# A change to a kernel

A Trainium2 kernel in raw Bass. Each change is traced through the code before it is run; then its result is given, and at the end why.

## The inputs

From the reference program:

~~~python
D_MODEL = 1024
BATCH = 1
SEQ = 512
DEPTH = 2
N_MIXERS = 2
HEAD_DIM = 64
ROPE_THETA = 10000.0
NORM_EPS = 1e-6
Q_BLOCK = 128
NSA_Q_HEADS = D_MODEL // HEAD_DIM
NSA_KV_HEADS = 4
NSA_GROUP = NSA_Q_HEADS // NSA_KV_HEADS
CMP_BLOCK = 32
CMP_STRIDE = 16
CMP_HIDDEN = 4 * HEAD_DIM
SEL_BLOCK = 64
SEL_TOPK = 8
SEL_Q_CHUNK = 32
NSA_WINDOW = 512
NSA_IN = NSA_Q_HEADS * HEAD_DIM + 6 * NSA_KV_HEADS * HEAD_DIM + 3 * NSA_Q_HEADS
SWA_Q_HEADS = D_MODEL // HEAD_DIM
SWA_KV_HEADS = 2
SWA_GROUP = SWA_Q_HEADS // SWA_KV_HEADS
SWA_WINDOW = 128
SWA_IN = SWA_Q_HEADS * HEAD_DIM + 2 * SWA_KV_HEADS * HEAD_DIM
MLP_HIDDEN = 4 * D_MODEL
DEPTH_2 = 1
N_MEM = 256
MIX_WIDTH = D_MODEL
POOL_WIDTH = MIX_WIDTH // 2
POOL_GROUPS = 4
POOL_GROUP_DIM = POOL_WIDTH // POOL_GROUPS
POOL_WINDOWS = (2, 4, 8, 16)
GLA_VALUE_WIDTH = MIX_WIDTH - POOL_WIDTH
GLA_KEY_WIDTH = GLA_VALUE_WIDTH // 2
GLA_HEADS = 4
GLA_DK = GLA_KEY_WIDTH // GLA_HEADS
GLA_DV = GLA_VALUE_WIDTH // GLA_HEADS
def setup_inputs(seed=0):
    out = dict(first_inputs(seed))
    for name, value in second_inputs(seed + 1).items():
        if name != "x":
            out[name + "_2"] = value
    return out
def setup_inputs(seed=0):
    import zlib
    import numpy as np
    out = dict(_drawn_inputs(seed))
    spreads = {}
    factors = {'nsa_phi_b1': 8.0,
     'nsa_phi_b2': 4.213,
     'swa_sinks': 4.701,
     'norm_mix_w_2': 2.809,
     'pool_scale_2': 6.114,
     'gk_b_2': 5.683,
     'gla_norm_w_2': 7.009,
     'norm_xattn_w_2': 8.0,
     'norm_mem_w_2': 8.0,
     'norm_ffn_w_2': 3.079,
     'ffn_conv_b_2': 26.8}
    for name, (base, spread) in spreads.items():
        noise = np.random.default_rng([zlib.crc32(name.encode()), seed]).standard_normal(out[name].shape)
        drawn = base * np.exp(spread * noise) if base else spread * noise
        out[name] = __import__('jax').numpy.asarray(drawn.astype(out[name].dtype))
    for name, factor in factors.items():
        out[name] = (out[name] * factor).astype(out[name].dtype)
    return out
~~~

## The kernel

This version passes the check below. Parts that the changes do not touch are left out, as marked.

~~~python
from contextlib import ExitStack
import concourse.bass as bass
import numpy as np
from concourse import mybir
F32 = mybir.dt.float32
F32R = mybir.dt.float32r
I32 = mybir.dt.int32
ALU = mybir.AluOpType
ACT = mybir.ActivationFunctionType
X = mybir.AxisListType.X
P = 128
D = 1024
S = 512
DC = D // P
SC = S // P
HD = 64
HEADS = D // HD
GROUPS = 4
NCMP = (S - 32) // 16 + 1
# ... lines 20 to 23 left out
RING = 4
# ... lines 25 to 33 left out
FF_GROUPS = (8, 8, 6)
# ... lines 35 to 39 left out
FIRST = {}
_n = 0
for _name, _count in STAGES:
    FIRST[_name] = _n
# ... lines 44 to 62 left out
def place_of_units():
    n = {name: FIRST[name] for name, _ in STAGES}
    of = list(range(UNITS))
# ... lines 66 to 72 stand in the diff
    stage("ffn", ((0, 16), (32, 8), (16, 16), (52, 8), (40, 12), (60, 8)))
    assert sorted(of) == list(range(UNITS))
    return of
PLACE = place_of_units()
class Plan:
    def __init__(self, name, before=None):
        self.name, self.nsa = name, name == "nsa"
        self.blocks, self.turns, self.copies = BLOCKS[name], TURNS[name], COPIES[name]
        self.works = [(g, kind, j) for g in range(GROUPS) for kind, j in ORDER[name]]
# ... lines 82 to 85 left out
        scores, exps, turned = (0, 0, 0) if before is None else before.ends
        copied = dict(act=0, dve=0) if before is None else dict(before.copied)
        self.t_bank = 3 if self.nsa else 4
        self.scored, self.expd, self.turn, self.copy = [], [], [], []
        self.s_free, self.t_free, self.nth = [], [], []
        last_s, last_t, n = {}, {}, self.nth0
        for w, (g, kind, j) in enumerate(self.works):
# ... lines 93 to 122 left out
        self.after, self.values = {}, []
        for w, (g, kind, j) in enumerate(self.works):
# ... lines 125 to 140 left out
        g, kind, j = self.works[w]
# ... lines 142 to 146 left out
    def work_of(self, g, kind, j):
        return self.works.index((g, kind, j))
# ... lines 149 to 156 left out
PLAN_NSA = Plan("nsa")
PLAN_SWA = Plan("swa", PLAN_NSA)
LAG = 2
ROTS = (8, 8, 4, 4, 4, 4, 8, 4, 4, 4, 4)
def rot_count(index):
    return 16 * sum(ROTS[i] for i in range(index % 2, index + 1, 2))
class Count:
    def __init__(self, sem, start=0):
        self.sem, self.base, self.turn, self.per, self.inner = sem, start, None, 0, 0
    def add(self, n=1):
# ... lines 167 to 190 left out
def build(nc, src, out):
    ctx = ExitStack()
    sb0 = (nc.sbuf_base + 63) // 64 * 64
    def at(name, kib, shape, dt=F32):
        return nc.alloc_sbuf_tensor_at(name, shape, dt, offset=sb0 + int(kib * KB))
    def sem(name):
        return ctx.enter_context(nc.semaphore(name))
    def scratch(name, shape):
        return nc.dram_tensor(name, shape, F32, kind="Internal").ap()
    ps = ctx.enter_context(nc.psum_tensor("ps", [P, 8, S], F32))
    x = at("x", 0, [P, DC, S])
    ah = at("ah", 16, [P, DC, S], F32R)
    al = at("al", 32, [P, DC, S], F32R)
    y = at("y", 48, [P, DC, S])
    raw = at("raw", 64, [P, RING, DC, P])
    wh = at("wh", 80, [P, RING, DC, P], F32R)
    wl = at("wl", 96, [P, RING, DC, P], F32R)
# ... lines 208 to 213 left out
    cond = at("cond", k1 + 0.375, [P, DC])
# ... lines 215 to 219 left out
    w0 = k1 + 2.5
    assert w0 + 68 <= 207.75, w0
    def small(name):
        a, b = COL[name]
        return sm[:, a:b]
    hh = at("hh", w0, [P, DC, S], F32R)
    hl = at("hl", w0 + 16, [P, DC, S], F32R)
    ada_mlp = at("ada_mlp", w0 + 32, [P, RING, 1024])
    acc_mlp = at("acc_mlp", w0 + 48, [P, 2, 1024])
    sqs = tt[:, 2]
# ... lines 230 to 243 stand in the diff
    kc_l = at("kc_l", w0 + 63, [P, 4, 32], F32R)
    vc_f = at("vc_f", w0 + 63.5, [P, 4, HD])
    gates = at("gates", w0 + 64.5, [P, SC, P])
# ... lines 247 to 291 left out
    xq = at("xq", w0 + 40, [P, DC, S])
# ... lines 293 to 299 left out
    lo_done = sem("lo_done")
    unit_used = sem("unit_used")
    evac = sem("evac")
# ... lines 303 to 309 left out
    adb_in = [sem(f"adb_in{i}") for i in range(2)]
    adb_used = sem("adb_used")
    adc_in = [sem(f"adc_in{i}") for i in range(RING)]
    adc_used = sem("adc_used")
    ada_sum = sem("ada_sum")
# ... lines 315 to 334 left out
    rot_kept = [sem(f"rot_kept{i}") for i in range(2)]
    kc_made = sem("kc_made")
    kc_kept = sem("kc_kept")
    vc_kept = sem("vc_kept")
# ... lines 339 to 344 stand in the diff
    comp_kept = sem("comp_kept")
    gate_made = sem("gate_made")
# ... lines 347 to 351 left out
    sc_made = sem("sc_made")
# ... lines 353 to 364 left out
    pv_made = sem("pv_made")
    o_high = sem("o_high")
    o_split = sem("o_split")
# ... lines 368 to 406 left out
    ROUND = 1.5 * 2 ** 23
    PI_IN = float(np.nextafter(np.float32(np.pi), np.float32(0)))
# ... lines 409 to 419 stand in the diff
    def small_at(name):
        return lambda c: small(name)[:, c:c + 1]
# ... lines 422 to 425 left out
    def pt_free(eng, plan, n):
        if n - plan.nth0 >= 4:
            eng.wait_ge(pv_made, plan.after_work(n - 4)[1])
        elif not plan.nsa:
            for index in (9, 10):
                eng.wait_ge(rot_kept[index % 2], rot_count(index))
# ... lines 432 to 434 left out
    def _(sp):
        sp.dma_start(sm[:], src["small"]).then_inc(small_in, 16)
        sp.dma_start(pos_i[:], src["pos"]).then_inc(small_in, 16)
        def units(a, b):
            for u in range(a, b):
                if u >= RING:
                    sp.wait_ge(lo_done, u - (RING - 1))
                sp.dma_start(raw[:, u % RING].rearrange("p k m -> p (k m)"), src["units"][PLACE[u]]).then_inc(raw_in[u % RING], 16)
        def load_q(plan, g, j):
            sp.dma_start(qs[:, j].bitcast(F32), qscr[4 * g + j]).then_inc(q_in[j], 16)
        def load_k(plan, g, branch):
            to = plan.k_slot(g, branch)
            sp.dma_start(ks[:, to].bitcast(F32), kscr[branch, g].rearrange("h p t -> p h t")).then_inc(k_in[to], 16)
        def next_loads(plan, g):
            branches = (0, 1) if plan.nsa else (0,)
            for pair in range(2):
                for j in (2 * pair, 2 * pair + 1):
                    sp.wait_ge(sc_made, plan.scored[plan.work_of(g, branches[-1], j)][-1])
                    load_q(plan, g + 1, j)
                    if not plan.nsa and j == 0:
                        load_k(plan, g + 1, 0)
                    if plan.nsa and j == 1:
                        sp.wait_ge(sc_made, plan.scored[plan.work_of(g, 0, 3)][-1])
                        load_k(plan, g + 1, 0)
            if plan.nsa:
                load_k(plan, g + 1, 1)
        def ada_load_in(n):
            if n >= 2:
                sp.wait_ge(adb_used, n - 1)
            sp.dma_start(ada_in2[:, n % 2], src["ada"][16 + n]).then_inc(adb_in[n % 2], 16)
        def ada_load_mlp(n):
            if n >= RING:
                sp.wait_ge(adc_used, n - RING + 1)
            sp.dma_start(ada_mlp[:, n % RING], src["ada"][16 + ADA_NSA + n]).then_inc(adc_in[n % RING], 16)
        for n in range(16):
            if n >= RING:
                sp.wait_ge(ada_first, n - RING + 1)
            sp.dma_start(ada0[:, n % RING], src["ada"][n]).then_inc(ada_in[n % RING], 16)
            if n == RING - 1:
                sp.dma_start(x[:], src["xT"]).then_inc(x_in, 16)
        sp.wait_ge(trig_made, 2)
        sp.dma_start(trscr, ang[:, 4:6]).then_inc(trig_kept, 16)
        units(0, RING)
        sp.wait_ge(trig_kept, 16)
# ... lines 479 to 494 stand in the diff
        for j in range(4):
            load_q(PLAN_NSA, 0, j)
        load_k(PLAN_NSA, 0, 1)
        units(FIRST["nsa_out"], FIRST["nsa_out"] + RING)
        sp.wait_ge(comp_kept, 16 * 5)
        sp.wait_ge(vb_clear, 1)
# ... lines 501 to 514 stand in the diff
        sp.wait_ge(rot_kept[0], rot_count(6))
        load_k(PLAN_SWA, 0, 0)
        sp.wait_ge(rot_kept[1], rot_count(7))
        for j in range(4):
            load_q(PLAN_SWA, 0, j)
        units(FIRST["swa_out"], FIRST["swa_out"] + RING)
        for g in range(GROUPS - 1):
            sp.wait_ge(rot_kept[(8 + g) % 2], rot_count(8 + g))
            next_loads(PLAN_SWA, g)
        units(FIRST["swa_out"] + RING, FIRST["xq"] + RING)
        sp.wait_ge(evac, BANKS_MIX_OUT)
        sp.dma_start(me[:], src["memT"]).then_inc(x_in, 16)
        units(FIRST["xq"] + RING, UNITS)
        for c in range(0, DC, 2):
            sp.wait_ge(out_ready, c + 2)
            sp.dma_start(out[:, c:c + 2], ah_f[:, c:c + 2]).then_inc(out_kept, 16)
        sp.wait_ge(out_kept, 16 * DC // 2)
    @block.gpsimd
    def _(pool):
        def low(u, slot):
            pool.wait_ge(hi_done, u + 1)
            nc.gpsimd.tensor_tensor(wl[:, slot], raw[:, slot], wh[:, slot].bitcast(F32), ALU.subtract).then_inc(lo_done, 1)
# ... lines 537 to 575 left out
    def _(pe):
        done = [0]
# ... lines 578 to 580 left out
        def products(out_ap, slot, high, low, k0=0, ks=DC, first=True, last=True, ready=None):
            for k in range(ks):
                if ready is not None:
                    pe.wait_ge(ready[0], ready[1] + k + 1)
                nc.tensor.matmul(out_ap, wh[:, slot, k], high[:, k0 + k], start=first and k == 0, stop=False)
                nc.tensor.matmul(out_ap, wl[:, slot, k], high[:, k0 + k], start=False, stop=False)
                mm = nc.tensor.matmul(out_ap, wh[:, slot, k], low[:, k0 + k], start=False, stop=last and k == ks - 1)
            return mm
        def products_t(bank, slot, high, low, tokens, ready=None):
# ... lines 590 to 599 left out
        def gemm(first, count, high, low, turned=False, tokens=S, ks=DC, ready=None):
            n0 = done[0] - first
            def one(u, slot):
                n = u + n0
                bank = (slot + n0) % RING
                bank_free(n)
                pe.wait_ge(lo_done, u + 1)
                if turned:
                    mm = products_t(bank, slot, high, low, tokens, ready)
                else:
                    mm = products(ps[:, bank, 0:tokens], slot, high, low, ks=ks, ready=ready)
                mm.then_inc(unit_used, 1)
            over_units(pe, first, first + count, one)
            done[0] += count
        def gemm_pairs(first, pairs, high, low, tokens=S):
            for u in range(first, first + 2 * pairs, 2):
                n, slot = done[0], u % RING
# ... lines 617 to 630 left out
        def quarters(bank, squares_of, start, stop, tokens=S):
# ... lines 632 to 635 left out
        def spread_out(bank, inverses, tokens=S):
            rows = tokens // 4
# ... lines 638 to 642 left out
        def root_spread(slot, tokens=S):
            pe.wait_ge(inv_made, squares[0])
            spread_out(4 + (squares[0] - 1) % 2, rs[:, slot], tokens).then_inc(spread, 1)
# ... lines 646 to 655 left out
                root_spread(1, tokens)
# ... lines 657 to 663 stand in the diff
            quarters(4 + q % 2, sqs, True, False)
            pe.wait_ge(sq_made, DC * (q + 1))
            quarters(4 + q % 2, sq[:, 1], False, True).then_inc(sq_used, DC)
            gemms_squared[0] += 1
            squares[0] += 1
            root_spread(slot)
        def ada(sums, rows):
            for m in range(8):
                mm = nc.tensor.matmul(sums[:, m:m + 1], rows[:, m * P:(m + 1) * P],
                                      small("ones")[:, 0:1], start=True, stop=True)
            mm.then_inc(ada_sum, 1)
        def attention(plan):
            pe.wait_ge(evac, done[0])
            works = plan.works
            def bank_read(of):
                if of is not None:
                    what, count = of
                    pe.wait_ge(cmp_read if what == "cmp" else p_made, count)
            def bank_copied(of):
                if of is not None:
                    engine, count = of
                    pe.wait_ge(copied(engine), count)
            def score(w):
# ... lines 687 to 701 left out
                slot = plan.k_slot(g, kind)
                pe.wait_ge(k_in[slot], plan.k_loads(g))
                for i, b, col in plan.blocks:
                    bank = plan.s_bank(w, b)
                    bank_read(plan.s_free[w][bank])
                    k0, k1 = plan.keys(i)
# ... lines 708 to 716 left out
                    mm.then_inc(sc_made, 1)
            def turn(w):
# ... lines 719 to 728 left out
                pe.wait_ge(p_scaled, n + 1)
# ... lines 730 to 735 stand in the diff
                            mm = nc.tensor.transpose(ps[:, plan.t_bank + b, col + c * P:col + (c + 1) * P],
                                                     pr[:, n % 3, at0:at0 + P], small("ident"))
                    mm.then_inc(p_turned, 1)
            def value(unit):
                g, kind, pair = unit
                bank = 6 + plan.pair_of(unit) % 2
                if kind == "cmp":
                    engine, count = plan.copy[plan.work_of(g, "cmp", 0)][2]
                    pe.wait_ge(copied(engine), count)
                    pe.wait_ge(vb_in, 64)
                    nc.tensor.matmul(ps[:, bank], vb[:, g, pair * P:(pair + 1) * P], ptc[:],
                                     start=False, stop=False).then_inc(pv_made, 1)
# ... lines 748 to 754 left out
                first = kind == 0
                if first and plan.pairs + plan.pair_of(unit) >= 2:
                    pe.wait_ge(o_split, plan.pairs + plan.pair_of(unit) - 1)
# ... lines 758 to 766 left out
                mm.then_inc(pv_made, 1)
            for t in range(len(works) + LAG + 1):
                if t < len(works):
                    score(t)
                if LAG <= t < len(works) + LAG:
# ... lines 772 to 784 stand in the diff
                    gemm(u + 4, 4, ah, al)
                elif b == 7:
                    gemm_squared(u, hh, hl, 0, ready=(hid_made, hid0 + 8 * grp), midway=sums)
# ... lines 788 to 794 left out
        for part in range(2):
            pe.wait_ge(ada_first, 8 * (part + 1))
# ... lines 797 to 827 stand in the diff
            for c in range(2):
# ... lines 829 to 837 stand in the diff
        gemm(FIRST["swa_in"], 2, ah, al, ready=(a_ready, A_READY["swa_in"]))
        gemm(FIRST["swa_in"] + 2, 1, ah, al, turned=True)
        gemm(FIRST["swa_in"] + 3, 8, ah, al)
# ... lines 841 to 846 left out
        gemm(u, 7, ah, al, ready=(a_ready, A_READY["mix_in"]))
        pe.wait_ge(evac, done[0] - 6)
# ... lines 849 to 869 left out
                mm = nc.tensor.transpose(ps[:, 4 + c, i * P:(i + 1) * P], ke[:, c, i * P:(i + 1) * P], small("ident"))
# ... lines 871 to 949 left out
        for what, grp in FFN_BLOCKS:
# ... lines 951 to 954 left out
            else:
                ready = (hid_made, 64 + sum(FF_GROUPS[:grp]))
# ... lines 957 to 962 left out
    def _(dve):
# ... lines 964 to 966 left out
        units = [0]
# ... lines 968 to 975 left out
        def rms(slot, tokens=S):
# ... lines 977 to 998 left out
        def norm(src_t, gain, shift, high, low, tokens=S, root=True):
# ... lines 1000 to 1021 left out
        def bank():
            b = banks[0] % RING
            banks[0] += 1
            units[0] += 1
            dve.wait_ge(unit_used, units[0])
            return ps[:, b]
# ... lines 1028 to 1033 left out
        def banks_loop(count, one, steps=0):
# ... lines 1035 to 1044 left out
        v.tensor_copy(ident_r[:], small("ident"))
# ... lines 1046 to 1050 left out
        for half in range(2):
# ... lines 1052 to 1059 left out
        def ada_read_out(part, sums):
            link(v.tensor_tensor(mod[:, part * 8:part * 8 + 8] if isinstance(part, int) else mod[:, bass.ds(part * 8, 8)],
                                 sums,
                                 small("ada_b")[:, bass.ds(part * 8, 8)], ALU.add))
        def ada_coef(layer, which):
            def m(p):
                return mod[:, 48 * layer + 8 * p:48 * layer + 8 * p + 8]
            def g(i):
                return small("norm_g")[:, 32 * layer + 8 * i:32 * layer + 8 * i + 8]
            gain, part = {0: (0, 1), 1: (None, 0), 2: (1, 2), 3: (2, 4), 4: (None, 3), 5: (3, 5)}[which]
            if gain is None:
                link(v.tensor_copy(coef[:, layer, which], m(part)))
            else:
                link(v.scalar_tensor_tensor(out=coef[:, layer, which], in0=m(part), scalar=1.0, in1=g(gain), op0=ALU.add,
                                            op1=ALU.mult))
# ... lines 1075 to 1090 left out
        for which in range(2):
            ada_coef(0, which)
        norm(x, coef_at(0, 0), coef_at(0, 1), ah, al, root=False)
        rots = [0]
        def rotary(to, whole=False, query=False):
# ... lines 1096 to 1106 left out
            v.tensor_tensor(to[:, 3], a, sin, ALU.mult).then_inc(evac, 1)
            v.tensor_tensor(to[:, 1], b, sin, ALU.mult)
            v.tensor_tensor(to[:, 2], b, cos, ALU.mult).then_inc(evac, 1)
            dve.wait_ge(evac, banks[0])
            v.tensor_tensor(to[:, 0], to[:, 0], to[:, 1], ALU.subtract)
            v.tensor_tensor(to[:, 2], to[:, 2], to[:, 3], ALU.add).then_inc(kc_made if whole else rot_sum, 1)
# ... lines 1113 to 1117 left out
            low, high = rot_low_of(index), rot_high_of(index).bitcast(F32)
            if query:
                op = v.scalar_tensor_tensor(out=low, in0=to[:, 0:4:2], scalar=HEAD_SCALE, in1=high,
                                            op0=ALU.mult, op1=ALU.subtract)
# ... lines 1122 to 1143 stand in the diff
                op = v.scalar_tensor_tensor(out=xb_l[kind][:, j].rearrange("p (g n) -> p g n", g=4),
                                            in0=x2[:, kind, :, 2 * j:2 * j + 16 * NCMP - 15:16],
                                            scalar=small("pe")[:, 16 * kind + j:16 * kind + j + 1],
                                            in1=xb_h[kind][:, j].bitcast(F32).rearrange("p (g n) -> p g n", g=4),
                                            op0=ALU.add, op1=ALU.subtract)
            op.then_inc(xb_made, 1)
        def attention(plan):
            works = plan.works
            def maxima(w, meanwhile):
                g, kind, j = works[w]
                if kind == "cmp":
                    meanwhile()
                    dve.wait_ge(sc_made, plan.scored[w][0])
                    if g:
                        dve.wait_ge(p_turned, plan.turn[plan.work_of(g - 1, "cmp", 0)][2])
# ... lines 1159 to 1165 left out
                for c, (i, b, col) in enumerate(plan.blocks):
                    dve.wait_ge(sc_made, plan.scored[w][plan.bank_end(c)])
                    k0, k1 = plan.keys(i)
# ... lines 1169 to 1178 left out
            def factor(w):
                g, kind, j = works[w]
                dve.wait_ge(p_made, plan.expd[w][-1])
                if kind == "cmp":
# ... lines 1183 to 1186 left out
                    v.tensor_tensor(st4[:, 3].rearrange("p (i h) -> p i h", i=SC),
                                    st4[:, 2].rearrange("p (i h) -> p i h", i=SC),
                                    gates[:, :, 12 * g:12 * g + 12:3], ALU.mult).then_inc(cmp_factor, 1)
# ... lines 1190 to 1194 left out
            def copy(w):
# ... lines 1196 to 1198 left out
                n = plan.nth[w]
                for b, (engine, cols) in enumerate(plan.copies):
# ... lines 1201 to 1206 stand in the diff
                c = plan.pair_of(unit)
                dve.wait_ge(o_high, plan.pairs + c + 1)
                v.tensor_tensor(al[:, c], ps[:, 6 + c % 2], ah[:, c].bitcast(F32), ALU.subtract).then_inc(o_split, 1)
            for t in range(len(works) + LAG + 3):
                def last():
# ... lines 1212 to 1215 left out
                else:
                    last()
                if LAG <= t < len(works) + LAG:
                    copy(t - LAG)
# ... lines 1220 to 1229 stand in the diff
                if c == 2:
                    dve.wait_ge(sq_used, DC * stds[0])
                    op = v.tensor_tensor(sqs, sq[:, 0], sq[:, 1], ALU.add)
                else:
                    dve.wait_ge(sq_added, 6 * summed[0] + c - 2)
                    op = v.tensor_tensor(sqs, sq[:, (c - 1) % 2], sqs, ALU.add)
                op.then_inc(sq_added, 1)
# ... lines 1237 to 1242 stand in the diff
                def up(c):
                    k = hid[0]
                    t = rs[:, k % 2]
                    v.tensor_scalar(t, bank(), 0.0, None, ALU.max).then_inc(evac, 1)
                    dve.wait_ge(evac, banks[0])
# ... lines 1248 to 1251 left out
                def down(c):
                    if grp == 0:
# ... lines 1254 to 1275 stand in the diff
                        for which in range(5):
                            ada_coef(1, which)
                    squared_out(lambda c: v.tensor_tensor(y[:, c], bank(), y[:, c], ALU.add))
                    continue
# ... lines 1280 to 1313 stand in the diff
        v.tensor_scalar(kc_f[0:HD, :, 0:NCMP], ps[0:HD, 4, 0:4 * NCMP].rearrange("p (g n) -> p g n", g=4),
                        small("b2k")[0:HD], None, ALU.add)
        for g in range(GROUPS):
# ... lines 1317 to 1319 left out
        v.tensor_tensor(kc_l[:], kc_f[:], kc_h[:].bitcast(F32), ALU.subtract).then_inc(comp_ready, 1)
        dve.wait_ge(gate_made, 1)
# ... lines 1322 to 1341 stand in the diff
        for _ in range(4):
            rotary(pair_s, query=True)
        attention(PLAN_SWA)
# ... lines 1345 to 1350 left out
        def out_bank(o, rows=P, cols=S, scale=None):
            b = bank()[0:rows, 0:cols]
            (v.tensor_copy(o, b) if scale is None else v.tensor_scalar(o, b, scale, None, ALU.mult)).then_inc(evac, 1)
# ... lines 1354 to 1388 left out
        def values(c):
# ... lines 1390 to 1500 left out
        for what, grp in FFN_BLOCKS:
# ... lines 1502 to 1539 left out
    def _(act):
# ... lines 1541 to 1546 left out
        one = small("ones")[:, 0:1]
# ... lines 1548 to 1550 left out
        def highs(first, last):
            def high(u, slot):
                act.wait_ge(raw_in[slot], (u // RING + 1) * 16 if isinstance(u, int) else (u - slot) * 4 + 16)
                if not isinstance(u, int) or u >= RING:
                    act.wait_ge(unit_used, u - (RING - 1))
                a.copy(wh[:, slot], raw[:, slot]).then_inc(hi_done, 1)
            over_units(act, first, min(last, UNITS), high)
# ... lines 1558 to 1572 left out
        def root(slot, tokens=S):
            act.wait_ge(sq_used, squared[0])
            rows = tokens // 4
# ... lines 1576 to 1578 left out
        def highs_of_norm(high, shift=None, tokens=S):
# ... lines 1580 to 1598 left out
        def rotated(index, made_of, grp=None, branch=0):
            r = index % 2
            act.wait_ge(rot_sum, index + 1)
            if index >= 2:
                act.wait_ge(rot_kept[r], rot_count(index - 2))
            a.activation(rot_high_of(index), made_of[:, 0:4:2], ACT.Copy,
                         scale=1.0 if grp is None else HEAD_SCALE).then_inc(rot_high, 1)
            act.wait_ge(rot_made, index + 1)
            for low_part, rot in enumerate((rot_high_of(index), rot_low_of(index))):
                for half in range(2):
                    src_ap = rot[:, half].bitcast(F32)
                    if grp is not None:
                        row = 64 * low_part + 32 * half
                        act.dma_start(qscr[4 * grp:4 * grp + 4, row:row + 32], src_ap).then_inc(rot_kept[r], 16)
                        continue
                    for twice in range(2):
                        row = 64 * twice + 32 * half
                        act.dma_start(kscr[branch, :, low_part, row:row + 32], src_ap).then_inc(rot_kept[r], 16)
        def token_highs(kind):
            act.wait_ge(x2_in[kind], 32)
            if kind:
                act.wait_ge(x2_in[0], 32)
                act.wait_ge(xb_made, 1)
            for j in range(16):
                op = a.activation(xb_h[kind][:, j].rearrange("p (g n) -> p g n", g=4),
                                  x2[:, kind, :, 2 * j:2 * j + 16 * NCMP - 15:16], ACT.Identity,
                                  bias=small("pe")[:, 16 * kind + j:16 * kind + j + 1])
            op.then_inc(xb_high, 1)
        highs(4, 6)
        act.wait_ge(kc_made, 1)
        for half in range(2):
            act.dma_start(cscr[0, :, 32 * half:32 * half + 32], pair[:, 2 * half]).then_inc(kc_kept, 16)
        highs(6, 8)
        for n in range(2):
            act.wait_ge(evac, 2 + n + 1)
            act.dma_start(cscr[1, 2 * n:2 * n + 2], vtmp[:, n]).then_inc(vc_kept, 16)
# ... lines 1635 to 1652 stand in the diff
                act.dma_start(kcscr[:, part, 64 * twice:64 * twice + 64].rearrange("g d n -> d g n"),
                              tile[0:HD].bitcast(F32)).then_inc(comp_kept, 16)
        act.dma_start(vcscr.rearrange("g n d -> n g d"), vc_f[0:32]).then_inc(comp_kept, 16)
        def attention(plan):
            works = plan.works
            def exponentials(w):
# ... lines 1659 to 1668 left out
                for c, (i, b, col) in enumerate(plan.blocks):
                    act.wait_ge(nm_made, 4 * n + (plan.bank_end(c) + 1 if plan.nsa else 4))
                    k0, k1 = plan.keys(i)
# ... lines 1672 to 1691 left out
            def high(unit):
# ... lines 1693 to 1703 left out
        def mlp(name, b0, hid0):
            u = FIRST[name]
            hid = hid0
            for b, (what, grp) in enumerate(MLP_BLOCKS):
# ... lines 1708 to 1713 left out
                elif b < 7:
                    highs(u + RING, u + DC + RING)
                else:
                    highs_and_squares(u, y, b0 + UNITS_MLP - DC)
# ... lines 1718 to 1724 stand in the diff
        squares(x, (x_new, 0))
# ... lines 1726 to 1822 left out
        for what, grp in FFN_BLOCKS:
# ... lines 1824 to 1841 left out
def unit_tiles(w, order=None):
    rows, cols = w.shape
# ... lines 1844 to 1862 left out
    units = [flat(unit_tiles(np.concatenate([halves(kc, 4), vc, halves(q, HEADS), halves(ks, 4), halves(kw, 4),
                                             vs, vw, g], axis=1)))]
    for kind in range(2):
# ... lines 1866 to 1870 left out
    units.append(flat(unit_tiles(np.concatenate([halves(q, HEADS), halves(k4, 4), v], axis=1))))
# ... lines 1872 to 1886 left out
    units = np.concatenate(units)
# ... lines 1888 to 1901 left out
        b1=by_chunk(i["nsa_phi_b1"][0]), b2k=np.pad(i["nsa_phi_b2"][0, 0][:, None], ((0, HD), (0, 0))),
# ... lines 1903 to 1914 left out
    ada = i["ada_w"].reshape(2, DC, P, 6, D).transpose(0, 3, 1, 2, 4).reshape(96, P, D)
    xt = i["x"][0].T.reshape(DC, P, S).transpose(1, 0, 2)
    mem = i["mem_2"][0].T.reshape(DC, P, MEM).transpose(1, 0, 2)
    return dict(units=units, small=table, ada=ada, xT=xt, memT=mem,
                pos=np.broadcast_to(i["positions"], (P, S)))
# ... lines 1920 to 1934 left out
~~~

## The check

Each version is built for the chip and then run in the instruction-level simulator with its race detector on. The run must end, and the outputs must be finite and agree with the reference within bounds. A version can fail by a data race, a semaphore race, a deadlock, NaN or inf, wrong values, a read of memory that it has not written, or a refusal by the build. The simulator fills memory that was never written with NaN and refuses most reads of bytes that still belong to an earlier tile. The race detector takes semaphore waits and drains, with what follows from them, as order. Queue order serves between TensorE's matmuls and transposes, except in the row-tile case below; on another engine it does not order a compute instruction's write after an earlier compute instruction's read, whatever the distance. It also counts as data races, when nothing orders them, two engines on one PSUM bank and 32-partition quadrant, reads included; two matmuls from different row tiles of one tiling mode into one bank and quadrant; and two Pool instructions in which different Q7 cores both read or both write the same 16 partitions, the cores being counted from each operand's start partition. A wait on an engine's compute instruction covers its earlier compute instructions. Most reads of SBUF or PSUM bytes last written under another tensor's name are refused, padding included.

## Change 1, to the kernel above

~~~diff
--- before.py
+++ after.py
@@ -66,7 +66,8 @@
     def stage(name, runs):
         got = [n[name] + a + k for a, count in runs for k in range(count)]
         of[n[name]:n[name] + len(got)] = got
-    stage("nsa_in", ((0, 4), (12, 4), (16, 4), (20, 1), (4, 8)))
+    stage("nsa_in", [(0, 4), (12, 4), (16, 4), (4, 8)] + [(21 + 4 * kind + u, 1) for kind in range(2) for u in (0, 2, 1, 3)]
+          + [(20, 1)])
     stage("swa_in", ((8, 2), (10, 1), (0, 8)))
     for name in ("mlp0", "mlp1"):
         stage(name, [(8 * b, 8) for b in (0, 2, 1, 4, 3, 6, 5, 7)])
@@ -230,14 +231,15 @@
     ada0 = at("ada0", w0, [P, RING, 1024])
     acc0 = at("acc0", w0 + 64, [P, 1024])
     pair = at("pair", w0, [P, 4, S])
-    acc_in = at("acc_in", w0 + 36, [P, 1024])
+    acc_in = at("acc_in", 112, [P, 1024])
     rot_h = at("rot_h", w0 + 12, [P, 2, 2, S], F32R)
     rot_l = at("rot_l", w0 + 20, [P, 2, 2, S], F32R)
     vv = at("vv", w0 + 28, [P, 2, SC, 4 * HD])
     vtmp = at("vtmp", 48, [P, 2, S])
     ada_in2 = at("ada_in2", 116, [P, 2, 1024])
     xb_h = [at(f"xb_h{i}", (w0 + 44, 48)[i], [P, 16, 4 * NCMP], F32R) for i in range(2)]
-    xb_l = [at(f"xb_l{i}", (w0 + 52, w0)[i], [P, 16, 4 * NCMP], F32R) for i in range(2)]
+    xb_l = [at(f"xb_l{i}", (w0 + 52, w0 + 36)[i], [P, 16, 4 * NCMP], F32R) for i in range(2)]
+    hp = at("hp", 60, [P, 2, 2 * P])
     h1 = at("h1", w0 + 60, [P, 2, 2, 4 * NCMP])
     kc_f = at("kc_f", w0 + 62, [P, 4, 32])
     kc_h = at("kc_h", w0 + 62.5, [P, 4, 32], F32R)
@@ -339,6 +341,8 @@
     x2_in = [sem(f"x2_in{i}") for i in range(2)]
     xb_high = sem("xb_high")
     xb_made = sem("xb_made")
+    phi_turned = sem("phi_turned")
+    h1_sum = sem("h1_sum")
     h1_made = sem("h1_made")
     comp_made = sem("comp_made")
     comp_ready = sem("comp_ready")
@@ -409,11 +413,13 @@
     def kv_place(n, pair):
         return (2, 3, 6, 7)[2 * (n % 2) + n // 4], n // 2 % 2 * 256 + pair * P
     A_READY = {k: DC * i for i, k in enumerate(("nsa_in", "mlp0", "swa_in", "mlp1", "mix_in", "xq", "mem", "ffn"))}
-    BANKS_MIX_OUT = FIRST["xq"] - 4
+    BANKS_MIX_OUT = FIRST["xq"] - 6
     FFN_BLOCKS = (("up", 0), ("down", 0), ("up", 1), ("down", 1), ("up", 2), ("down", 2))
     HEAD_SCALE = HD ** -0.5
     MLP_BLOCKS = (("up", 0), ("down", 0), ("up", 1), ("down", 1), ("up", 2), ("down", 2), ("up", 3), ("down", 3))
-    ADA_NSA, ADA_MLP = 24, 56
+    ADA_NSA, ADA_MLP = 16, 64
+    ADA_WORKS = {**{w: w for w in range(8)}, **{w + 6: w for w in range(8, 16)}}
+    ADA_TURNS = {9: 0, 24: 1}
     block = ctx.enter_context(nc.Block())
     def coef_at(layer, which):
         return lambda c: coef[:, layer, which, c:c + 1]
@@ -479,16 +485,17 @@
         sp.wait_ge(t_made, DC)
         sp.dma_start(trig[:], trscr).then_inc(trig_in, 16)
         units(RING, 8)
-        sp.wait_ge(kc_kept, 32)
-        sp.wait_ge(vc_kept, 32)
-        for kind in range(2):
+        def load_tokens(kind):
             for half in range(2):
                 sp.dma_start(x2[64 * half:64 * half + 64, kind, :, 0:S - half],
                              cscr[kind].rearrange("g d t -> d g t")[:, :, half:S]).then_inc(x2_in[kind], 16)
-        for n in range(ADA_NSA):
-            if 8 + n < FIRST["nsa_out"]:
-                units(8 + n, 9 + n)
-            ada_load_in(n)
+        units(8, 9)
+        sp.wait_ge(vc_kept, 32)
+        load_tokens(1)
+        units(9, 10)
+        sp.wait_ge(kc_kept, 32)
+        load_tokens(0)
+        units(10, FIRST["nsa_out"])
         for index in (4, 5):
             sp.wait_ge(rot_kept[index % 2], rot_count(index))
         load_k(PLAN_NSA, 0, 0)
@@ -501,14 +508,18 @@
         sp.dma_start(kcs[:].bitcast(F32), kcscr.rearrange("g h p n -> p g h n")).then_inc(kcs_in, 16)
         for j in range(4):
             sp.dma_start(vb[32 * j:32 * j + 32, :, HD * j:HD * j + HD], vcscr.rearrange("g n d -> n g d")).then_inc(vb_in, 16)
+        for n in range(2):
+            ada_load_in(n)
         for g in range(GROUPS - 1):
             next_loads(PLAN_NSA, g)
-        units(FIRST["nsa_out"] + RING, FIRST["mlp0"] + RING)
+            for n in range(2 + 5 * g, min(7 + 5 * g, ADA_NSA)):
+                ada_load_in(n)
+        sp.wait_ge(pv_made, len(PLAN_NSA.values))
         for n in range(ADA_MLP):
             ada_load_mlp(n)
-            u = FIRST["mlp0"] + RING + n
+            u = FIRST["nsa_out"] + RING + n
             units(u, u + 1)
-        units(FIRST["mlp0"] + RING + ADA_MLP, FIRST["swa_in"] + RING)
+        units(FIRST["nsa_out"] + RING + ADA_MLP, FIRST["swa_in"] + RING)
         sp.wait_ge(t_made, 3 * DC)
         sp.dma_start(trig[:], trscr).then_inc(trig_in, 16)
         units(FIRST["swa_in"] + RING, FIRST["swa_out"])
@@ -657,7 +668,7 @@
         def gemm_squared(first, high, low, slot, ready=None, ks=DC, midway=None):
             for c in range(DC):
                 gemm(first + c, 1, high, low, ready=ready, ks=ks)
-                if c == 3 and midway:
+                if c == DC - 2 and midway:
                     midway()
             q = squares[0]
             pe.wait_ge(sq_added, 6 * (gemms_squared[0] + 1))
@@ -730,6 +741,9 @@
                 place = {i: b * S + col for i, b, col in plan.blocks}
                 for b, parts in enumerate(plan.turns):
                     bank_copied(plan.t_free[w][b])
+                    if plan.nsa and b == 2 and w in ADA_TURNS:
+                        pe.wait_ge(adb_used, 8 * (ADA_TURNS[w] + 1))
+                        ada(ps[:, plan.t_bank + b, 256:264], acc_in)
                     for kb, col in parts:
                         for c, i in enumerate(plan.queries(kb)):
                             at0 = place[i] + (kb - plan.keys(i)[0]) * P
@@ -772,13 +786,15 @@
                     turn(t - LAG)
                 for unit in plan.after.get(t - LAG, ()):
                     value(unit)
+        def ada_late(k):
+            pe.wait_ge(adc_used, 8 * (k + 1))
+            ada(ps[:, 6, 8 * k:8 * k + 8], acc_mlp[:, k % 2])
         def mlp(name, hid0):
             u = FIRST[name]
             for b, (what, grp) in enumerate(MLP_BLOCKS):
                 def sums():
                     if name == "mlp0" and b:
-                        pe.wait_ge(adc_used, 8 * b)
-                        ada(ps[:, 6, 8 * b:8 * b + 8], acc_mlp[:, (b - 1) % 2])
+                        ada_late(b)
                 if what == "up":
                     gemm(u, 4, ah, al, ready=(a_ready, A_READY[name]))
                     sums()
@@ -797,31 +813,37 @@
             ada(ps[:, 6 + part, 0:8], acc0)
             if part == 0:
                 root_spread(1)
-        def ada_in_sum(k):
-            pe.wait_ge(adb_used, 8 * (k + 1))
-            ada(ps[:, 7, 8 * k:8 * k + 8], acc_in)
         u = FIRST["nsa_in"]
         gemm(u, RING, ah, al, ready=(a_ready, 0))
         gemm(u + RING, 4, ah, al)
         gemm_pairs(u + 8, 2, ah, al)
-        ada_in_sum(0)
-        gemm(u + 12, 1, ah, al, turned=True)
-        gemm(u + 13, 8, ah, al)
-        for m in range(4):
+        gemm(u + 12, 8, ah, al)
+        for kind in range(2):
             n = done[0]
             bank_free(n)
+            pe.wait_ge(xb_made, kind + 1)
+            rows = 4 * NCMP
+            o = ps[0:rows, n % RING, 0:2 * P].rearrange("p (a f) -> p a f", a=2)
             for half in range(2):
-                v = FIRST["phi"] + 2 * m + half
-                pe.wait_ge(lo_done, v + 1)
-                if half == 0:
-                    pe.wait_ge(xb_made, m // 2 + 1)
-                products(ps[:, n % RING, 0:4 * NCMP], v % RING, xb_h[m // 2], xb_l[m // 2], k0=8 * half,
-                         first=half == 0, last=half == 1).then_inc(unit_used, 1)
+                v = u + 20 + 4 * kind + 2 * half
+                slot = v % RING
+                pe.wait_ge(lo_done, v + 2)
+                for k in range(DC):
+                    high, low = xb_h[kind][:, DC * half + k], xb_l[kind][:, DC * half + k]
+                    nc.tensor.matmul(o, high, wh[:, slot:slot + 2, k], start=half == 0 and k == 0, stop=False)
+                    nc.tensor.matmul(o, high, wl[:, slot:slot + 2, k], start=False, stop=False)
+                    mm = nc.tensor.matmul(o, low, wh[:, slot:slot + 2, k], start=False, stop=half == 1 and k == DC - 1)
+                mm.then_inc(unit_used, 2)
             done[0] += 1
-            if m == 0:
-                ada_in_sum(1)
+        gemm(u + 28, 1, ah, al, turned=True)
+        for kind in range(2):
+            pe.wait_ge(evac, done[0] - 2 + kind)
+            for m in range(2):
+                mm = nc.tensor.transpose(ps[:, 4 + kind, 4 * NCMP * m:4 * NCMP * (m + 1)],
+                                         hp[0:4 * NCMP, kind, m * P:(m + 1) * P], small("ident")[0:4 * NCMP, 0:4 * NCMP])
+            mm.then_inc(phi_turned, 1)
         w2 = small("w2").rearrange("p (k c d) -> p k c d", k=2, c=2)
-        pe.wait_ge(h1_made, 4)
+        pe.wait_ge(h1_made, 2)
         for c in range(2):
             mm = nc.tensor.matmul(ps[0:HD, 4, 0:4 * NCMP], w2[:, 0, c], h1[:, 0, c], start=c == 0, stop=c == 1)
         for g in range(GROUPS):
@@ -829,9 +851,8 @@
                 mm = nc.tensor.matmul(ps[0:NCMP, 5, g * HD:(g + 1) * HD], h1[:, 1, c, g * NCMP:(g + 1) * NCMP],
                                       w2[:, 1, c], start=c == 0, stop=c == 1)
         mm.then_inc(comp_made, 1)
-        ada_in_sum(2)
         attention(PLAN_NSA)
-        gemm_squared(FIRST["nsa_out"], ah, al, 0, ready=(o_split, 0))
+        gemm_squared(FIRST["nsa_out"], ah, al, 0, ready=(o_split, 0), midway=lambda: ada_late(0))
         square_sums()
         mlp("mlp0", 0)
         square_sums()
@@ -1122,22 +1143,16 @@
             else:
                 op = v.tensor_tensor(low, to[:, 0:4:2], high, ALU.subtract)
             op.then_inc(rot_made, 1)
-        adas = [0]
-        def ada_in_steps(count):
-            for n in range(adas[0], adas[0] + count):
-                if n and n % 8 == 0:
-                    dve.wait_ge(ada_sum, 2 + n // 8)
-                    ada_read_out(1 + n // 8, ps[:, 7, n - 8:n])
-                dve.wait_ge(adb_in[n % 2], 16 * (n // 2 + 1))
-                w = ada_in2[:, n % 2]
-                if n % 8 == 0:
-                    op = v.tensor_scalar(acc_in[:], w, cond[:, 0:1], None, ALU.mult)
-                else:
-                    dve.wait_ge(adb_used, n)
-                    op = v.scalar_tensor_tensor(out=acc_in[:], in0=w, scalar=cond[:, n % 8:n % 8 + 1], in1=acc_in[:],
-                                                op0=ALU.mult, op1=ALU.add)
-                op.then_inc(adb_used, 1)
-            adas[0] += count
+        def ada_in_step(n):
+            dve.wait_ge(adb_in[n % 2], 16 * (n // 2 + 1))
+            w = ada_in2[:, n % 2]
+            if n % 8 == 0:
+                op = v.tensor_scalar(acc_in[:], w, cond[:, 0:1], None, ALU.mult)
+            else:
+                dve.wait_ge(adb_used, n)
+                op = v.scalar_tensor_tensor(out=acc_in[:], in0=w, scalar=cond[:, n % 8:n % 8 + 1], in1=acc_in[:],
+                                            op0=ALU.mult, op1=ALU.add)
+            op.then_inc(adb_used, 1)
         def token_blocks(kind):
             dve.wait_ge(xb_high, kind + 1)
             for j in range(16):
@@ -1201,6 +1216,9 @@
                     if engine != "dve":
                         continue
                     dve.wait_ge(p_turned, plan.turn[w][b])
+                    if plan.nsa and b == 2 and w in ADA_TURNS:
+                        dve.wait_ge(ada_sum, 3 + ADA_TURNS[w])
+                        ada_read_out(2 + ADA_TURNS[w], ps[:, plan.t_bank + b, 256:264])
                     pt_free(dve, plan, n)
                     v.tensor_copy(pt[:, n % 4, b * S:b * S + cols], ps[:, plan.t_bank + b, 0:cols]).then_inc(pt_dve, 1)
             def split(unit):
@@ -1220,10 +1238,14 @@
                 for unit in plan.after.get(t - LAG - 2, ()):
                     if plan.is_last(unit):
                         split(unit)
+                if plan.nsa and t in ADA_WORKS:
+                    ada_in_step(ADA_WORKS[t])
         summed = [0]
-        def squared_out(one):
+        def squared_out(one, meanwhile=None):
             for c in range(DC):
                 one(c).then_inc(evac, 1)
+                if meanwhile:
+                    meanwhile(c)
                 if c < 2:
                     continue
                 dve.wait_ge(sq_made, DC * stds[0] + c)
@@ -1237,6 +1259,19 @@
             summed[0] += 1
         def copy_out():
             squared_out(lambda c: v.tensor_copy(y[:, c], bank()))
+        def ada_step(n):
+            dve.wait_ge(adc_in[n % RING], 16 * (n // RING + 1))
+            w, a = ada_mlp[:, n % RING], acc_mlp[:, n // 8 % 2]
+            if n % 8 == 0:
+                op = v.tensor_scalar(a, w, cond[:, 0:1], None, ALU.mult)
+            else:
+                dve.wait_ge(adc_used, n)
+                op = v.scalar_tensor_tensor(out=a, in0=w, scalar=cond[:, n % 8:n % 8 + 1], in1=a,
+                                            op0=ALU.mult, op1=ALU.add)
+            op.then_inc(adc_used, 1)
+        def ada_take(k):
+            dve.wait_ge(ada_sum, 5 + k)
+            ada_read_out(4 + k, ps[:, 6, 8 * k:8 * k + 8])
         def mlp(layer):
             hid = [32 * layer]
             for b, (what, grp) in enumerate(MLP_BLOCKS):
@@ -1254,22 +1289,6 @@
                         v.tensor_copy(y[:, c], bank()).then_inc(evac, 1)
                     else:
                         v.tensor_tensor(y[:, c], bank(), y[:, c], ALU.add).then_inc(evac, 1)
-                def ada_step(n):
-                    k = n // 8
-                    if n % 8 == 5 and k:
-                        dve.wait_ge(ada_sum, 5 + k)
-                        ada_read_out(4 + k, ps[:, 6, 8 * k:8 * k + 8])
-                    if n >= ADA_MLP:
-                        return
-                    dve.wait_ge(adc_in[n % RING], 16 * (n // RING + 1))
-                    w, a = ada_mlp[:, n % RING], acc_mlp[:, k % 2]
-                    if n % 8 == 0:
-                        op = v.tensor_scalar(a, w, cond[:, 0:1], None, ALU.mult)
-                    else:
-                        dve.wait_ge(adc_used, n)
-                        op = v.scalar_tensor_tensor(out=a, in0=w, scalar=cond[:, n % 8:n % 8 + 1], in1=a,
-                                                    op0=ALU.mult, op1=ALU.add)
-                    op.then_inc(adc_used, 1)
                 if b == 7:
                     if layer == 0:
                         ada_coef(0, 5)
@@ -1280,34 +1299,36 @@
                 for c in range(DC):
                     (up if what == "up" else down)(c)
                     if layer == 0:
-                        ada_step(8 * b + c)
+                        ada_step(8 * (b + 1) + c)
+                        if c == 5 and b:
+                            ada_take(b)
         dve.wait_ge(trig_in, 16)
         rotary(pair, whole=True)
         for n in range(2):
             v.tensor_copy(vtmp[:, n], bank()).then_inc(evac, 1)
-        ada_in_steps(2)
         for _ in range(2):
             rotary(pair)
-            ada_in_steps(1)
         for branch in range(2):
             for half, b in enumerate(pair_banks()):
                 op = v.tensor_copy(vv[:, branch, 2 * half:2 * half + 2], b.rearrange("p (i f) -> p i f", i=2))
                 op.then_inc(evac, 1)
-            ada_in_steps(2)
-        v.tensor_copy(gates[:].rearrange("p i f -> p (i f)"), bank()).then_inc(evac, 1)
         for n in range(4):
             rotary(pair, query=True)
-            ada_in_steps(2)
-            if n % 2:
-                token_blocks(n // 2)
-        for m in range(4):
+            if n < 2:
+                token_blocks(n)
+        for kind in range(2):
             n = banks[0]
             banks[0] += 1
-            units[0] += 2
+            units[0] += 4
             dve.wait_ge(unit_used, units[0])
-            v.tensor_scalar(h1[:, m // 2, m % 2], ps[:, n % RING, 0:4 * NCMP], small("b1")[:, m:m + 1], None,
-                            ALU.add).then_inc(evac, 1)
-            ada_in_steps(2)
+            v.tensor_copy(hp[0:4 * NCMP, kind], ps[0:4 * NCMP, n % RING, 0:2 * P]).then_inc(evac, 1)
+        v.tensor_copy(gates[:].rearrange("p i f -> p (i f)"), bank()).then_inc(evac, 1)
+        for kind in range(2):
+            dve.wait_ge(phi_turned, kind + 1)
+            for m in range(2):
+                op = v.tensor_scalar(h1[:, kind, m], ps[:, 4 + kind, 4 * NCMP * m:4 * NCMP * (m + 1)],
+                                     small("b1")[:, 2 * kind + m:2 * kind + m + 1], None, ALU.add)
+            op.then_inc(h1_sum, 1)
         v.memset(kc_f[:], 0.0)
         link(v.memset(vc_f[:], 0.0))
         dve.wait_ge(comp_made, 1)
@@ -1322,20 +1343,19 @@
         for index in (4, 5):
             dve.wait_ge(rot_kept[index % 2], rot_count(index))
         v.memset(vb[:], 0.0).then_inc(vb_clear, 1)
-        dve.wait_ge(ada_sum, 5)
-        ada_read_out(4, ps[:, 7, 16:24])
         attention(PLAN_NSA)
-        for which in range(2, 5):
-            ada_coef(0, which)
-        copy_out()
+        ada_coef(0, 2)
+        ada_coef(0, 4)
+        squared_out(lambda c: v.tensor_copy(y[:, c], bank()), lambda c: [ada_step(n) for n in (2 * c, 2 * c + 1) if n < 8])
+        ada_take(0)
+        ada_coef(0, 3)
         add_y(0, 2)
         norm(x, coef_at(0, 3), coef_at(0, 4), ah, al)
         mlp(0)
         add_y(0, 5)
         norm(x, coef_at(1, 0), coef_at(1, 1), ah, al)
         dve.wait_ge(trig_in, 32)
-        dve.wait_ge(ada_sum, 12)
-        ada_read_out(11, ps[:, 6, 56:64])
+        ada_take(7)
         ada_coef(1, 5)
         rotary(pair_s)
         v.tensor_copy(vv[:, 0, :, 0:P], bank().rearrange("p (i f) -> p i f", i=SC)).then_inc(evac, 1)
@@ -1635,18 +1655,18 @@
         for branch in range(2):
             highs(8 + 2 * branch, 10 + 2 * branch)
             rotated(branch, pair, branch=branch)
-        highs(12, 17)
-        act.wait_ge(evac, 13)
+        highs(12, 16)
+        for n in range(4):
+            highs(16 + 2 * n, 18 + 2 * n)
+            rotated(2 + n, pair, grp=n)
+            if n < 2:
+                token_highs(n)
+        highs(24, 33)
+        act.wait_ge(evac, 23)
         a.activation(gates[:], gates[:], ACT.Sigmoid).then_inc(gate_made, 1)
-        for n in range(4):
-            highs(17 + 2 * n, 19 + 2 * n)
-            rotated(2 + n, pair, grp=n)
-            if n % 2:
-                token_highs(n // 2)
-        for m in range(4):
-            highs(25 + 2 * m, 27 + 2 * m)
-            act.wait_ge(evac, 22 + m)
-            a.activation(h1[:, m // 2, m % 2], h1[:, m // 2, m % 2], ACT.Gelu_apprx_tanh).then_inc(h1_made, 1)
+        for kind in range(2):
+            act.wait_ge(h1_sum, kind + 1)
+            a.activation(h1[:, kind], h1[:, kind], ACT.Gelu_apprx_tanh).then_inc(h1_made, 1)
         act.wait_ge(comp_ready, 1)
         for part, tile in enumerate((kc_h, kc_l)):
             for twice in range(2):
@@ -1718,7 +1738,7 @@
                 u += DC
         attention(PLAN_NSA)
         u = FIRST["nsa_out"]
-        n = 25
+        n = 23
         highs_and_squares(u, y, n)
         n += 8
         root(0)
~~~

### Trace

1. Hunks in order.
 - Stage order of `nsa_in`: now 29 places, with phi inside it and the gate unit last.
 - SBUF: `acc_in` to 112, `xb_l[1]` to w0+36, new `hp` at 60.
 - Semaphores: `phi_turned`, `h1_sum` added.
 - Constants: `BANKS_MIX_OUT` minus 6, `ADA_NSA` 16, `ADA_MLP` 64, `ADA_WORKS`, `ADA_TURNS`.
 - SP: token loads split, `ada_load_in` moved among the `next_loads`, a `pv_made` wait before `ada_load_mlp`.
 - PE: midway at c == 6, `ada` inside `turn` (bank 5, columns 256:264), `ada_late` (bank 6), phi with weights moving, transposes into banks 4 and 5.
 - DVE: `ada_in_step` in the attention loop, `ada_step`/`ada_take`, `hp` and `h1` writes, `squared_out` with `meanwhile`.
 - ACT: reordered `highs`, gates at evac 23, gelu after `h1_sum`, n = 23.

2. Unit order. Old phi units per kind are 2m+half. The order (0,2,1,3) gives (m0,h0),(m1,h0),(m0,h1),(m1,h1). PE takes v = 20+4·kind+2·half, slots 0:2 or 2:4, so the two slots are m = 0 and 1 of one half. 4+4+4+8+8+1 = 29, which the `sorted(of)` assertion accepts.

3. Bank counts. DVE evacuations: 2+2+4+4+8 = 20, phi 21 and 22, gates 23. ACT waits `evac, 23` for the gates; PE waits 21 and 22 before the transposes. Units used: 20, 24, 28, 29. The old total was 25 for 29 units (offset 4); the new total is 23, so offset 6 matches `BANKS_MIX_OUT`, and n = 23 matches.

4. Phi operands. Stationary is [128,124], moving [128,2,128], output [124,2,128] = 256 fp32 in one bank. Transposes are [124,128] to [128,124] with a 124×124 identity. `h1` is read from bank 4+kind after `phi_turned` kind+1. PE rewrites bank 4 only after `h1_made` 2, which follows `h1_sum` 2. Legal and ordered.

5. Does `hp` (60 to 62) overwrite a live `x2`? The line placing `x2` is left out. If it lies there, the last reads are ACT's, covered by `xb_high` 2, and DVE's in `token_blocks(1)`, covered by the later `dve.wait_ge(evac, banks[0])` of rotary n = 2, since a wait on an instruction covers that engine's earlier ones.

6. Does SP starve the early units? `units(8, 9)` needs lo_done 5. `vc_kept` needs only raw units below 8, as ACT reaches it after `highs(6, 8)`. `kc_kept` precedes it on ACT. The start-up does not block.

7. Ada in the MLP. Step n needs load n, and load n needs `adc_used` n-3. Steps 0..7 run at c = 0..3 of `nsa_out`, before PE waits for 8 at c == 6. In `mlp0` block b runs steps 8(b+1)..8(b+1)+7 for b = 0..6, reaching 63. `ada_late(b)` waits 8(b+1), already met. Accumulator b%2 is reused in block b+1, after `ada_take(b)` in block b. Sound.

8. The attention-time sums. `ADA_TURNS` {9: 0, 24: 1}: turn(9) runs at t = 11 and wants `adb_used` 8, given by steps at t = 0..7. Step 8 at t = 14 overwrites `acc_in` after copy(9) at t = 11. Which works are "cmp" and which engine copies bank 2 are left-out lines, so this placement is not judged.

9. The loads feeding those steps. SP issues `for n in range(2): ada_load_in(n)`, then `next_loads(PLAN_NSA, 0)`, and only then n = 2..6. DVE runs `if plan.nsa and t in ADA_WORKS: ada_in_step(ADA_WORKS[t])` with ADA_WORKS[2] = 2, so step 2 comes at the end of t = 2. It starts with `dve.wait_ge(adb_in[0], 32)`. Load 0 gave `adb_in[0]` 16; only load 2 brings 32.

10. When can load 2 issue? Inside `next_loads(plan, 0)` SP waits on `sc_made` for `work_of(0, 1, j)` with j = 0..3, and on `work_of(0, 0, 3)`. `load_q` is per j and both branches use each of the four j, so group 0 holds eight branch works plus a cmp work. Can the last branch-1 score be very early, under some ORDER? At least five works (branch 1 j 0..3 and branch 0 j 3) must be scored, so the largest index is at least 4 whatever the order; the plain order puts it at 7 or 8.

11. Can PE score index 4 while DVE stands at the end of t = 2? PE's loop runs `score(t)` and then `turn(t - LAG)`. To reach score(4), PE must have passed turn(1) at t = 3. Score(4) also does `bank_read(plan.s_free[w][bank])`, waiting on `p_made` of an earlier work in that bank. Transposes occupy banks 3 to 5 and values 6 and 7, leaving banks 0 to 2 for scores. A branch work has 128+256+384+512 = 1280 score columns, so three banks: every branch work takes all of them. Score(4) therefore needs the exponentials of work 3 (or of work 2 if 3 is cmp). ACT's exponentials wait on `nm_made`, which DVE's maxima for that work give.

12. Is the cmp case a way out? With cmp at 3 and index 4 the last needed, score(4) could use work 2's exponentials. That requires the first five branch works to be exactly branch 1's four and branch 0's j = 3. `ADA_TURNS` 9 and 24 and the left-out ORDER do not show it. With branch 0 before branch 1, or interleaved by j, the last is at 7 or 8: score(7) comes after turn(4), which waits on `p_scaled` for work 4, whose factor depends on DVE past t = 2.

13. The ring. DVE at t = 2 waits for load 2 on `adb_in[0]`; SP sits in `next_loads` waiting for `sc_made` of a late group 0 score; PE waits for `p_made` or `p_scaled`; ACT and the scaling wait for DVE. No other queue issues `ada_load_in`. The removed code ran all of these loads before attention and had no such dependence.

14. Weighing. Numbering, bank counts, phi algebra and the late MLP sums hold. The circular wait of steps 9 to 13 is met at the start of NSA attention on every schedule, before any output exists. A left-out overlap of `xb_l[1]` or `acc_in` could be a race met earlier or later, but no printed line shows one. The forecast is a deadlock.

Verdict before the run: it deadlocks (chance of passing: 5 in 100).

### Result

The version deadlocked.

~~~text
DeadlockException: Deadlock detected!
simulate(): machine quiescent with 50 timeline(s) still parked — deadlock:
  core 0 I-1091: parked on SemWait { wait: SyncWait { sync_type: semaphore, id: 180, ant_name: Some("cmp_factor"), wait_mode: sem_ge_imm, wait_value: Some(1), wait_reg: None }, receive_overhead_ns: 35 }
  core 0 I-13538: parked on SemWait { wait: SyncWait { sync_type: semaphore, id: 118, ant_name: Some("adb_in0"), wait_mode: sem_ge_imm, wait_value: Some(32), wait_reg: None }, receive_overhead_ns: 11 }
  core 0 I-17229: parked on SemWait { wait: SyncWait { sync_type: semaphore, id: 173, ant_name: Some("nm_made"), wait_mode: sem_ge_imm, wait_value: Some(9), wait_reg: None }, receive_overhead_ns: 8 }
[cut]
~~~

## Trying a fix

Steps 9 and 13 found it: I-13538, waiting for 32 on `adb_in0`, is step 2 of the sums, starved of load 2. `nm_made` 9 and `cmp_factor` 1 are likely its followers; the message is cut. Each load can be put ahead of the `next_loads` whose scores lie beyond its step.

~~~diff
--- before.py
+++ after.py
@@ -509,9 +509,9 @@
         for j in range(4):
             sp.dma_start(vb[32 * j:32 * j + 32, :, HD * j:HD * j + HD], vcscr.rearrange("g n d -> n g d")).then_inc(vb_in, 16)
-        for n in range(2):
+        for n in range(8):
             ada_load_in(n)
         for g in range(GROUPS - 1):
             next_loads(PLAN_NSA, g)
-            for n in range(2 + 5 * g, min(7 + 5 * g, ADA_NSA)):
+            for n in range(8 + 4 * g, min(12 + 4 * g, ADA_NSA)):
                 ada_load_in(n)
         sp.wait_ge(pv_made, len(PLAN_NSA.values))
~~~

With nine works a group, loads 0 to 7 wait at most for t = 5, inside group 0. Loads 8 to 11 wait at most for t = 15, inside group 1, and feed steps through t = 17. Loads 12 to 15 follow group 2's operands and wait at most for t = 19. No circular wait remains there. A left-out overlap of `acc_in`, `ada_in2`, `hp` or `xb_l[1]` may still hide a race, as may the engine that copies bank 2. Chance of passing: 66 in 100.

The patched version passed the check.

The pass confirms that the circular wait is gone and that no second fault lay behind it in the simulator; the patched version was not run on a chip. The patch cures the fault and keeps the sums inside attention. SP now starts group 1's loads only once load 7's wait, `adb_used` 6, is met. The nine works a group rest on the left-out ORDER. Neither of the two changed `range` lines was tested alone.

## Why change 1 failed

The rule comes from the code: no increment may sit behind the wait that it is to satisfy. Before the change, SP issued every `ada_load_in` ahead of the attention loads, so none stood behind `sc_made`. A chip run was not made, but the same semaphore waits would likely hang it; the Trainium skill's page on debugging hangs names unsatisfiable waits as a usual cause.

The trace in hindsight. The forecast was right. Steps 9 to 11 decided it. Step 12 has one false step: with cmp at 3, indices 0 to 4 hold only four branch works, while five must be scored, so the last needed index is then at least 5 and the way out it describes cannot exist under any ORDER. The error does not weaken the forecast. The rest of step 12 holds for the orders it names, but the left-out ORDER does not show which one is used, and step 11 took the bank layout from `t_bank` and the column sum. The message bears on the order, not on the bank layout: `nm_made` 9 unmet while DVE is past its t = 2 maxima likely means that cmp lies among works 0 to 2, not at 3 as step 12 supposed. Step 8's doubt about where `ADA_TURNS` falls is settled for the simulator, since the patched version leaves those lines as they were and passes.

To carry over. When loads for another engine's in-loop steps move behind a queue's waits on that loop's progress, find for each step the latest wait ahead of its load and check that the loop can get there without that step.
